# A change to a kernel

A Trainium2 kernel in raw Bass. Each change is traced through the code before it is run; then its result is given, and at the end why.

## The inputs

From the reference program:

~~~python
D_MODEL = 1024
BATCH = 1
SEQ = 1024
DEPTH = 1
HEAD_DIM = 64
N_ATTN_HEADS = 12
ATTN_WIDTH = N_ATTN_HEADS * HEAD_DIM
CONV_CHANNELS = D_MODEL // 4
MIX_WIDTH = ATTN_WIDTH + CONV_CHANNELS
IN_WIDTH = 3 * ATTN_WIDTH + 2 * CONV_CHANNELS
CONV_WIDTH = 31
DILATED_BRANCHES = ((128, 1), (512, 4), (2048, 16))
ATTN_BLOCK = 128
ROPE_THETA = 500000.0
ROPE_DIM = HEAD_DIM // 4
N_EXPERTS = 32
TOP_K = 4
D_FF = D_MODEL
SWIGLU_LIMIT = 7.0
SWIGLU_ALPHA = 1.702
MOE_BLOCK = 128
PLE_DIM = 256
NORM_EPS = 1e-6
kernel_name = "hymba_dilated_conformer_moe_ple_layer"
_drawn_inputs = setup_inputs
def setup_inputs(seed: int = 0) -> dict:
    key = jax.random.key(seed)
    ks = jax.random.split(key, 24)
    f32 = jnp.float32
    nrm = lambda k, shape, scale: jax.random.normal(k, shape, f32) * scale
    gain = lambda k, shape: 1.0 + 0.05 * jax.random.normal(k, shape, f32)
    x = jax.random.normal(ks[0], (BATCH, SEQ, D_MODEL), f32)
    p = jax.random.normal(ks[1], (DEPTH, BATCH, SEQ, PLE_DIM), f32)
    offsets = jax.random.randint(ks[2], (BATCH, 1), 0, 4096, dtype=jnp.int32)
    positions = offsets + jnp.arange(SEQ, dtype=jnp.int32)[None, :]
    return {
        "x": x,
        "p": p,
        "positions": positions,
        "g_mix_pre": gain(ks[3], (DEPTH, D_MODEL)),
        "w_in": nrm(ks[4], (DEPTH, D_MODEL, IN_WIDTH), D_MODEL ** -0.5),
        "w_dw": nrm(ks[5], (DEPTH, CONV_WIDTH, 1, CONV_CHANNELS), CONV_WIDTH ** -0.5),
        "b_dw": nrm(ks[6], (DEPTH, CONV_CHANNELS), 0.01),
        "g_conv_ln": gain(ks[7], (DEPTH, CONV_CHANNELS)),
        "b_conv_ln": nrm(ks[8], (DEPTH, CONV_CHANNELS), 0.01),
        "w_out": nrm(ks[9], (DEPTH, MIX_WIDTH, D_MODEL), MIX_WIDTH ** -0.5),
        "g_mix_post": gain(ks[10], (DEPTH, D_MODEL)),
        "g_ffn_pre": gain(ks[11], (DEPTH, D_MODEL)),
        "w_router": nrm(ks[12], (DEPTH, D_MODEL, N_EXPERTS), D_MODEL ** -0.5),
        "b_router": nrm(ks[13], (DEPTH, N_EXPERTS), 0.01),
        "w_gate_up": nrm(ks[14], (DEPTH, N_EXPERTS, D_MODEL, 2 * D_FF), D_MODEL ** -0.5),
        "b_gate_up": nrm(ks[15], (DEPTH, N_EXPERTS, 2 * D_FF), 0.01),
        "w_down": nrm(ks[16], (DEPTH, N_EXPERTS, D_FF, D_MODEL), D_FF ** -0.5),
        "b_down": nrm(ks[17], (DEPTH, N_EXPERTS, D_MODEL), 0.01),
        "g_ffn_post": gain(ks[18], (DEPTH, D_MODEL)),
        "w_ple": nrm(ks[19], (DEPTH, PLE_DIM, D_MODEL), PLE_DIM ** -0.5),
        "w_ple_gate": nrm(ks[20], (DEPTH, D_MODEL, D_MODEL), D_MODEL ** -0.5),
        "g_ple_post": gain(ks[21], (DEPTH, D_MODEL)),
    }
def setup_inputs(seed=0):
    import zlib
    import numpy as np
    out = dict(_drawn_inputs(seed))
    spreads = {}
    factors = {'b_gate_up': 8.0, 'b_down': 8.0}
    for name, (base, spread) in spreads.items():
        noise = np.random.default_rng([zlib.crc32(name.encode()), seed]).standard_normal(out[name].shape)
        drawn = base * np.exp(spread * noise) if base else spread * noise
        out[name] = __import__('jax').numpy.asarray(drawn.astype(out[name].dtype))
    for name, factor in factors.items():
        out[name] = (out[name] * factor).astype(out[name].dtype)
    return out
~~~

## The kernel

This version passes the check below. Parts that the changes do not touch are left out, as marked.

~~~python
from contextlib import ExitStack
import concourse.bass as bass
from concourse import mybir
P = 128
F32 = mybir.dt.float32
F32R = mybir.dt.float32r
I32 = mybir.dt.int32
U32 = mybir.dt.uint32
ALU = mybir.AluOpType
ACT = mybir.ActivationFunctionType
T = 1024
D = 1024
# ... lines 13 to 21 left out
E = 32
TOPK = 4
DFF = 1024
PLE = 256
EPS = 1e-6
LIMIT = 7.0
ALPHA = 1.702
NEG = -1.0e30
TAIL = 32
GROUPS = P // TAIL
MAX_ITEMS = E + T * TOPK // (P + TAIL + 1)
MAX_BLOCKS = E + T * TOPK // P
PIECES = 12
RAW = 6
HI = 6
LO = 4
# ... lines 38 to 59 left out
def layer(nc, x, p_in, positions, g_mix_pre, w_in, w_dw, b_dw, g_conv_ln, b_conv_ln, w_out, g_mix_post,
# ... lines 61 to 63 left out
    with outer:
        stack = [outer]
        def sb(name, shape, dt=F32):
            return stack[-1].enter_context(nc.sbuf_tensor(name, shape, dt))
        def sem(name):
            return outer.enter_context(nc.semaphore(name))
        bank = outer.enter_context(nc.psum_tensor("bank", [P, 8, 512], F32))
        def banks(b, n=1):
            return bank[:, b:b + n, :].rearrange("p b c -> p (b c)")
# ... lines 73 to 76 left out
        bias_dram = nc.dram_tensor("bias_parts", (E, 2, 3 * D), F32, kind="Internal").ap()
        tab_dram = nc.dram_tensor("item_table", (P, 8), I32, kind="Internal").ap()
        cst = sb("cst", [P, 416 + 8])
        ident = cst[:, 0:128]
# ... lines 81 to 90 left out
        raw = sb("raw", [P, RAW, 4, 512])
# ... lines 92 to 109 left out
        S = [sb(f"S{i}", [P, T]) for i in range(4)]
# ... lines 111 to 158 left out
        first = early.take(E)
# ... lines 160 to 170 left out
        stack.append(moe)
        whi = sb("whi", [P, HI, 4, 512], F32R)
        wlo = sb("wlo", [P, LO, 4, 512], F32R)
# ... lines 174 to 189 stand in the diff
        ids = sb("ids", [P, 1], I32)
        ids_t = sb("ids_t", [P, 1], I32)
        one_r = sb("one_r", [P, P], F32R)
# ... lines 193 to 202 stand in the diff
        outer.enter_context(fin)
        stack.append(fin)
        wpg = raw[:, 0:4].rearrange("p a b c -> p (a b c)").rearrange("p (k n) -> p k n", k=KD)
        wpl = raw[:, 4].rearrange("p b c -> p (b c)").rearrange("p (k n) -> p k n", k=2)
        ptile = conv[:].rearrange("p c (t n) -> p (c t) n", n=PLE)
        pl = sb("pl", [P, NT, D])
        h2T = [sb(f"h2T{i}", [P, KD, P]) for i in range(2)]
        pT = [sb(f"pT{i}", [P, 2, P]) for i in range(2)]
        yg = [sb(f"yg{i}", [P, TOPK, D]) for i in range(2)]
        gfp = sb("gfp", [P, D])
        gpp = sb("gpp", [P, D])
        h2 = [sb("h2_0", [P, D])]
# ... lines 215 to 292 left out
        tab_in = sem("tab_in")
        stage3_end = sem("stage3_end")
        raw_in = [sem(f"raw_in{i}") for i in range(RAW)]
# ... lines 296 to 302 stand in the diff
        sig_done = sem("sig_done")
        gs_done = sem("gs_done")
        hid_ready = sem("hid_ready")
# ... lines 306 to 309 left out
        y_used = [sem(f"y_used{d}") for d in range(2)]
# ... lines 311 to 315 left out
        xlo_ready = sem("xlo_ready")
        ids_t_in = sem("ids_t_in")
        xgt_in = sem("xgt_in")
        bias_t_in = sem("bias_t_in")
# ... lines 320 to 322 left out
        tail_free = sem("tail_free")
        sums_ready = sem("sums_ready")
        gat_t_ready = sem("gat_t_ready")
        upc_t_ready = sem("upc_t_ready")
        sig_t_done = sem("sig_t_done")
        gs_t_done = sem("gs_t_done")
        hid_t_ready = sem("hid_t_ready")
        htt_done = sem("htt_done")
        ht_ready = sem("ht_ready")
        ytail_ready = sem("ytail_ready")
        ytail_out = sem("ytail_out")
# ... lines 334 to 338 left out
        bias_in = [sem(f"bias_in{k}") for k in range(2)]
        bias_used = [sem(f"bias_used{k}") for k in range(2)]
# ... lines 341 to 360 left out
        EXPERT, ROW, TWO, NTWO, LIVE, BEFORE, START, YROW = range(8)
        ITEM_MAX = {EXPERT: E - 1, ROW: E * T - P, TWO: 1, NTWO: MAX_ITEMS, LIVE: 1, BEFORE: MAX_ITEMS,
                    YROW: (MAX_BLOCKS - 1) * P}
        def read(eng, n, what):
            return eng.value_load(tab[0:1, bass.ds(n * 8 + what, 1)], min_val=0, max_val=ITEM_MAX[what])
        def hold(eng, s, value):
            eng.wait_ge(s, value)
            eng.sem_inc(tick, 1)
# ... lines 369 to 381 left out
        def width(i, c):
# ... lines 383 to 403 left out
            return banks(h) if s > LASTP else banks(2 * c + h)
        def col(v, n):
            return v.rearrange("(k p) -> p k", p=P)
# ... lines 407 to 428 stand in the diff
                self.reg = {f: eng.alloc_register(f"{name}_item{f}") for f in fields}
                self.twos = eng.alloc_register(f"{name}_twos")
                eng.reg_mov(self.twos, 0)
                self.ahead(0)
                if fetches:
                    self.fetched = eng.alloc_register(f"{name}_fetched")
                    eng.reg_mov(self.fetched, 2)
                    with eng.If(self.value(TWO) > 0):
                        eng.reg_mov(self.fetched, 1)
            def ahead(self, n):
                for f in self.fields:
                    self.eng.reg_mov(self.reg[f], read(self.eng, n, f))
            def value(self, f):
                return self.eng.snap(self.reg[f], min_val=0, max_val=ITEM_MAX[f])
            def run(self, body):
                eng = self.eng
                with eng.Fori(0, GROUPS_OF_ITEMS) as o:
                    with eng.If(self.value(LIVE) > 0):
                        with eng.Fori(o * GROUP, o * GROUP + GROUP) as n:
                            live, two = self.value(LIVE), self.value(TWO)
                            k1 = eng.snap(self.twos, min_val=0, max_val=MAX_ITEMS)
                            if self.fetches:
                                self.kf = eng.snap(self.fetched, min_val=1, max_val=MAX_ITEMS + 2)
                            with eng.If(live > 0):
                                with eng.If(two > 0):
                                    body(n, k1, True)
                                    eng.reg_add(self.twos, self.twos, 1)
                                    if self.fetches:
# ... lines 457 to 464 stand in the diff
            for t in range(NT):
                if t >= 2:
                    pool.wait_ge(ffn_dve, F5 * (t - 2) + TOPK)
                for k in range(TOPK):
                    pool.indirect_dma_start(out=yg[t % 2][:, k], out_offset=None, in_=y_dram,
                                            in_offset=bass.IndirectOffsetOnAxis(ap=row_of[:, t, k:k + 1], axis=0)
                                            ).then_inc(yg_in[t % 2], 16)
        def experts_pe(pe):
            def turn_rows(n):
                pe.wait_ge(xg_in, 16 * n + 16)
                pe.wait_ge(xlo_ready, n)
# ... lines 476 to 485 left out
            def turn_hidden(n, j):
                pe.wait_ge(hid_ready, 2 * n + j + 1)
                pe.wait_ge(hlo_ready, 2 * n + j)
                for k in range(4):
                    mm = pe.transpose(banks(HT)[:, k * P:k * P + P], hid[:, k * P:k * P + P], ident)
                mm.then_inc(ht_done, 1)
            def bias_pair(base, block, started):
                for d in range(2):
                    r = slice(TAIL * d, TAIL * d + 2)
                    mm = pe.matmul(banks(base + d), one_r[r, :], bsp[r, block, :], start=not (started and d == 0),
                                   stop=False)
                return mm
            def three(dst, stat_hi, stat_lo, kt, c, w, first, last):
                hi, lo = whi[:, c % HI, w], wlo[:, c % LO, w]
# ... lines 500 to 535 stand in the diff
                        mm = three(banks(2 + d), hhi, hlo, 2 * r + kk, c, 2 * kk + d, False, r == 3 and kk == 1)
                    if r == 3 and d == 0:
                        mm.then_inc(y_done, 1)
                return mm
            def tail_piece(n, k1, c):
                pe.wait_ge(hi_ready, PIECES * n + c + 1)
# ... lines 542 to 544 left out
                if c == 4:
                    pe.wait_ge(sums_ready, 2 * k1)
# ... lines 547 to 562 stand in the diff
                    for kk in range(2):
                        for j in range(GROUPS):
                            mm = pe.matmul(banks(ACC)[j * TAIL:j * TAIL + TAIL, 0:256], htail[:, 2 * r + kk],
# ... lines 566 to 575 stand in the diff
            pe.wait_ge(tab_in, 16)
            pe.wait_ge(bias_zero, 1)
            items = Items(pe, "pe", (LIVE, TWO), True)
            with pe.If(items.value(TWO) > 0):
# ... lines 580 to 582 left out
            def body(n, k1, tail):
                nk1 = k1 + tail
# ... lines 585 to 591 stand in the diff
                for c in range(PIECES):
                    pe.wait_ge(lo_ready, PIECES * n + c + 1)
                    mm = gate_piece(n, c, turns) if c < 8 else down_piece(n, c)
# ... lines 595 to 611 stand in the diff
                            turn_rows(n + 1)
                    if c in (9, 11):
                        with pe.If(nxt2 > 0):
                            tail_piece(n + 1, nk1, c + AHEAD - PIECES - 1)
                            tail_piece(n + 1, nk1, c + AHEAD - PIECES)
            items.run(body)
            pe.transpose(banks(HT)[:, 0:P], ident, ident).then_inc(stage4_end, 1)
# ... lines 619 to 668 left out
        def act_fin(act):
            act.activation(mark[:, 0:1], ident[:, 0:1], ACT.Copy).then_inc(stage4_end, 1)
# ... lines 671 to 731 left out
        def experts_dve(dve, finish_gates):
            def split_lo(n, c):
                dve.wait_ge(hi_ready, PIECES * n + c + 1)
                dve.tensor_tensor(wlo[:, c % LO], raw[:, c % RAW], whi[:, c % HI].bitcast(F32),
                                  ALU.subtract).then_inc(lo_ready, 1)
            def columns(n):
                dve.wait_ge(xhi_ready, n + 1)
# ... lines 739 to 780 stand in the diff
                dve.wait_ge(tail_free, PIECES * k1 + PIECES)
                dve.wait_ge(bias_d_in, 64 * fetched)
                dve.wait_ge(ytail_out, 64 * k1)
                dve.tensor_tensor(ysb_t[:], banks(ACC)[:, 0:256], bias_d[:], ALU.add).then_inc(ytail_ready, 1)
# ... lines 785 to 787 left out
            for c in range(LO):
                split_lo(0, c)
                if c == 1:
                    columns(0)
            dve.wait_ge(stage3_end, 4)
# ... lines 793 to 834 stand in the diff
        def out_dve(dve):
            def combine(t):
# ... lines 837 to 844 left out
            def ffn_var(t):
                st = st5[:, t]
                dve.wait_ge(ffn_act, 2 * t + 1)
                dve.tensor_scalar(st[:, 1:2], st[:, 0:1], 1.0 / D, EPS, ALU.mult, ALU.add).then_inc(ffn_dve, 1)
# ... lines 849 to 865 left out
            def ple_var(t):
                st = st5[:, t]
                dve.wait_ge(ple_act, 2 * t + 1)
                dve.tensor_scalar(st[:, 4:5], st[:, 3:4], 1.0 / D, EPS, ALU.mult, ALU.add).then_inc(ple_dve, 1)
# ... lines 870 to 898 left out
        def _(sp):
# ... lines 900 to 924 left out
            sp.dma_start(bias_all[:, 2 * DFF:3 * DFF], b_down[0]).then_inc(bias_raw_in, 16)
            for g in range(PAIRS):
# ... lines 927 to 934 left out
                if g == 0:
                    sp.wait_ge(bias_hi, 1)
                    sp.dma_start(bias_dram[:, 0, :], bias_top).then_inc(bias_out, 16)
                    sp.wait_ge(bias_lo, 1)
                    sp.dma_start(bias_dram[:, 1, :], bias_all).then_inc(bias_out, 16)
# ... lines 940 to 970 left out
            sp.wait_ge(tab_out, 16)
            sp.dma_start(tab[:], tab_dram.rearrange("(o p) c -> o (p c)", o=1)).then_inc(tab_in, 16)
# ... lines 973 to 984 stand in the diff
            live_r, expert_r = sp.alloc_register("sp_live"), sp.alloc_register("sp_expert")
            two_r, tails_r = sp.alloc_register("sp_two"), sp.alloc_register("sp_tails")
# ... lines 987 to 989 left out
            sp.reg_mov(two_r, read(sp, 0, TWO))
            sp.reg_mov(tails_r, 0)
            with sp.Fori(0, GROUPS_OF_ITEMS) as o:
                with sp.If(sp.snap(live_r, min_val=0, max_val=1) > 0):
                    with sp.Fori(o * GROUP, o * GROUP + GROUP) as n:
                        live = sp.snap(live_r, min_val=0, max_val=1)
                        e = sp.snap(expert_r, min_val=0, max_val=E - 1)
                        with sp.If(live > 0):
                            two = sp.snap(two_r, min_val=0, max_val=1)
                            tails = sp.snap(tails_r, min_val=0, max_val=MAX_ITEMS)
                            def slot_free(c):
                                read_by_tail = sp.snap(tails * PIECES + two * (c + 1), min_val=0, max_val=MAX_ITEMS * PIECES)
                                hold(sp, lo_ready, PIECES * n + c + 1)
                                sp.wait_ge(tail_free, read_by_tail)
# ... lines 1004 to 1009 left out
                            nxt = sp.snap(live_r, min_val=0, max_val=1)
                            with sp.If(nxt > 0):
                                sp.reg_mov(expert_r, read(sp, n + 1, EXPERT))
                                e2 = sp.snap(expert_r, min_val=0, max_val=E - 1)
                                for c in range(RAW):
                                    slot_free(RAW + c)
                                    expert_piece(sp, e2, c, c)
                                    if c in (3, 5):
                                        sp.wait_ge(bias_used[c // 4], n + 1)
                                        bias_rows(e2, c // 4)
                            sp.reg_mov(two_r, sp.snap(two_next, min_val=0, max_val=1))
                            sp.reg_mov(tails_r, sp.snap(tails_next, min_val=0, max_val=MAX_ITEMS))
            all_pieces = sp.snap(read(sp, P - 1, BEFORE) * PIECES, min_val=0, max_val=MAX_ITEMS * PIECES)
# ... lines 1023 to 1028 stand in the diff
            sp.wait_ge(stage4_end, 4)
# ... lines 1030 to 1035 stand in the diff
                load5(t)
            for t in range(NT):
                sp.wait_ge(ple_dve, L5 * t + L5)
# ... lines 1039 to 1044 left out
        def _(pool):
# ... lines 1046 to 1072 left out
            pool.dma_start(ids_t[0:TAIL], list_dram[P:P + TAIL, :]).then_inc(ids_t_in, 16)
# ... lines 1074 to 1077 left out
            pool.indirect_dma_start(out=xg[:], out_offset=None, in_=u2_dram,
                                    in_offset=bass.IndirectOffsetOnAxis(ap=ids[:], axis=0)).then_inc(xg_in, 16)
            pool.wait_ge(ids_t_in, 16)
# ... lines 1081 to 1088 stand in the diff
                               b_down[0, 0, j * 256:j * 256 + 256].partition_broadcast(TAIL)).then_inc(bias_d_in, 16)
            pool.wait_ge(xgt_in, 16)
            pool.wait_ge(bias_t_in, 64)
# ... lines 1092 to 1096 left out
            def prepare(n):
                row = read(pool, n, ROW)
                pool.wait_ge(xt4_done, n)
                pool.dma_start(ids[:], list_dram[bass.ds(row, P), :]).then_inc(ids_in, 16)
                hold(pool, ids_in, 16 * n + 16)
                pool.indirect_dma_start(out=xg[:], out_offset=None, in_=u2_dram,
                                        in_offset=bass.IndirectOffsetOnAxis(ap=ids[:], axis=0)).then_inc(xg_in, 16)
                with pool.If(read(pool, n, TWO) > 0):
                    k = read(pool, n, NTWO)
                    e = read(pool, n, EXPERT)
                    hold(pool, xtt_done, k)
                    pool.dma_start(ids_t[0:TAIL], list_dram[bass.ds(row + P, TAIL), :]).then_inc(ids_t_in, 16)
                    fetched = pool.snap(k + pool.snap(skew, min_val=1, max_val=2), min_val=1, max_val=MAX_ITEMS + 2)
                    hold(pool, ids_t_in, 16 * fetched)
                    pool.indirect_dma_start(out=xgt[0:TAIL], out_offset=None, in_=u2_dram,
                                            in_offset=bass.IndirectOffsetOnAxis(ap=ids_t[0:TAIL], axis=0)
# ... lines 1113 to 1121 stand in the diff
                        pool.dma_start(bias_d[j * TAIL:j * TAIL + TAIL],
                                       b_down[0, bass.ds(e, 1), j * 256:j * 256 + 256].rearrange("e n -> (e n)")
                                       .partition_broadcast(TAIL)).then_inc(bias_d_in, 16)
            pool.reg_mov(skew, 2)
            with pool.If(read(pool, 0, TWO) > 0):
                pool.reg_mov(skew, 1)
            with pool.Fori(0, GROUPS_OF_ITEMS) as o:
                with pool.If(read(pool, o * GROUP + 1, LIVE) > 0):
                    with pool.Fori(o * GROUP, o * GROUP + GROUP) as n:
                        with pool.If(read(pool, n + 1, LIVE) > 0):
# ... lines 1132 to 1140 left out
        def _(pe):
# ... lines 1142 to 1227 left out
            def fill(s, k0, k1):
# ... lines 1229 to 1232 left out
                base = s % 2 * 4
# ... lines 1234 to 1268 left out
            def turn_u2(t, half):
# ... lines 1270 to 1278 left out
                dst = banks(4 + half) if last else banks(7)
# ... lines 1280 to 1365 left out
        def _(act):
# ... lines 1367 to 1499 left out
            def split_hi(n, c):
                act.wait_ge(raw_in[c % RAW], raw_value(n, c))
                act.activation(whi[:, c % HI], raw[:, c % RAW], ACT.Copy).then_inc(hi_ready, 1)
            def columns(n):
                act.wait_ge(xt4_done, n + 1)
                act.activation(xhi[:].rearrange("p k n -> p (k n)"), banks(XT, 2), ACT.Copy).then_inc(xhi_ready, 1)
            def tail_columns(k1):
# ... lines 1507 to 1525 stand in the diff
                for d in range(2):
                    act.wait_ge(y_done, n + 1) if d == 0 else act.wait_ge(w_free, PIECES * n + PIECES)
                    act.activation(ysb[:, d * 512:d * 512 + 512], banks(2 + d), ACT.Copy).then_inc(y_used[d], 1)
                act.wait_ge(y_used[1], n + 1)
                act.dma_start(y_dram[bass.ds(row, P), :], ysb[:]).then_inc(y_out, 16)
            def tail_rows_out(k1, row):
                act.wait_ge(ytail_ready, k1 + 1)
                for j in range(GROUPS):
                    act.dma_start(y_dram[bass.ds(row + P, TAIL), j * 256:j * 256 + 256],
                                  ysb_t[j * TAIL:j * TAIL + TAIL]).then_inc(ytail_out, 16)
            act.wait_ge(out_done, NT)
            for c in range(HI):
                split_hi(0, c)
                if c == 4:
                    columns(0)
            act.activation(mark3, ident[:, 0:1], ACT.Copy).then_inc(stage3_end, 1)
# ... lines 1542 to 1544 left out
            items = Items(act, "act", (LIVE, TWO))
            with act.If(items.value(TWO) > 0):
                tail_columns(0)
# ... lines 1548 to 1584 stand in the diff
                        items.ahead(n + 1)
                        nxt, nxt2 = items.value(LIVE), items.value(TWO)
                    if tail and c == 9:
                        tail_rows_out(k1, row)
            items.run(body)
            act_fin(act)
        @block.vector
        def _(dve):
            dve.wait_ge(cst_in, 16)
            dve.wait_ge(vec_in, 32)
            def stat_x(t):
                dve.wait_ge(x_stat, t + 1)
                dve.tensor_scalar(stat[:, 24 + t:25 + t], stat[:, t:t + 1], 1.0 / D, EPS, ALU.mult, ALU.add).then_inc(x_var, 1)
# ... lines 1598 to 1623 left out
            for turn, dst in ((0.0, rs), (0.25, rc)):
# ... lines 1625 to 1637 left out
                dve.tensor_scalar(dst[:], dst[:], turn * TWO_PI, PI_IN, ALU.add, ALU.min).then_inc(angle_step, 1)
# ... lines 1639 to 1657 left out
            def rotate(g, m):
                dst = (qT, kT)[m][g % 2]
                dve.wait_ge(swap_in, 64 * (2 * g + m + 1))
                dve.tensor_tensor(dst[:], qsw[:], sinT[:], ALU.mult).then_inc(rot_step, 1)
                dve.wait_ge(rot_step, 2 * g + m + 1)
                dve.wait_ge(cos_part, 2 * g + m + 1)
                dve.tensor_tensor(dst[:], dst[:], rotc[:], ALU.add).then_inc(qk_ready, 1)
# ... lines 1665 to 1727 left out
            for s in range(LASTP):
# ... lines 1729 to 1738 left out
                if s == MEAN:
                    for half in range(2):
                        dve.wait_ge(ln_pe, half + 1)
                        for c in range(2):
                            src = conv[:, c, half * 512:half * 512 + 512]
# ... lines 1744 to 1768 left out
            def mix_var(t):
                st = st3[:, t % 2]
                dve.wait_ge(a3, A3 * t + 2)
                dve.tensor_scalar(st[:, 1:2], st[:, 0:1], 1.0 / D, EPS, ALU.mult, ALU.add).then_inc(norm3, 1)
# ... lines 1773 to 1784 left out
            def h_var(t):
                st = st3[:, t % 2]
                dve.wait_ge(a3, A3 * t + 4)
                dve.tensor_scalar(st[:, 4:5], st[:, 3:4], 1.0 / D, EPS, ALU.mult, ALU.add).then_inc(norm3, 1)
# ... lines 1789 to 1947 left out
    half = _ROPE_DIM // 2
# ... lines 1949 to 1980 left out
~~~

## The check

Each version is built for the chip and then run in the instruction-level simulator with its race detector on. The run must end, and the outputs must be finite and agree with the reference within bounds. A version can fail by a data race, a semaphore race, a deadlock, NaN or inf, wrong values, a read of memory that it has not written, or a refusal by the build. The simulator fills memory that was never written with NaN and refuses most reads of bytes that still belong to an earlier tile.

## Change 1, to the kernel above

~~~diff
--- before.py
+++ after.py
@@ -174,16 +174,15 @@
         hhi = sb("hhi", [P, KD, P], F32R)
         hlo = sb("hlo", [P, KD, P], F32R)
         ysb = sb("ysb", [P, D])
-        sums = sb("sums", [P, 256])
-        gat = sb("gat", [P, 512])
+        gat = sb("gat", [P, D])
         upc = sb("upc", [P, 512])
-        sig = sb("sig", [P, 512])
+        sig = sb("sig", [P, D])
         hid = sb("hid", [P, 512])
         ysb_t = sb("ysb_t", [P, 256])
         mark = sb("mark", [P, 1])
         xg = sb("xg", [P, D])
         xgt = sb("xgt", [P, D])
-        bias_t = sb("bias_t", [P, 2, 2, P])
+        bias_t = sb("bias_t", [P, 2, 256])
         bias_d = sb("bias_d", [P, 256])
         xhi = sb("xhi", [P, KD, P], F32R)
         xlo = sb("xlo", [P, KD, P], F32R)
@@ -193,10 +192,10 @@
         bsp = sb("bsp", [P, 3, 512], F32R)
         xt = sb("xt", [P, KD, TAIL])
         htail = sb("htail", [P, KD, TAIL])
-        gat_t = sb("gat_t", [P, P])
-        upc_t = sb("upc_t", [P, P])
-        sig_t = sb("sig_t", [P, P])
-        hid_t = sb("hid_t", [P, P])
+        gat_t = sb("gat_t", [P, 256])
+        upc_t = sb("upc_t", [P, 256])
+        sig_t = sb("sig_t", [P, 256])
+        hid_t = sb("hid_t", [P, 256])
         stack.pop()
         moe.close()
         fin = ExitStack()
@@ -296,7 +295,7 @@
         hi_ready = sem("hi_ready")
         lo_ready = sem("lo_ready")
         w_free = sem("w_free")
-        gate_done = sem("gate_done")
+        up_done = sem("up_done")
         table_set = sem("table_set")
         gu_used = sem("gu_used")
         gat_ready = sem("gat_ready")
@@ -407,22 +406,17 @@
         def expert_piece(sp, e, c, slot):
             dst = raw[:, slot]
             if c < 8:
-                half, p = c // 4, c % 4
-                rows = w_gate_up[0, bass.ds(e, 1), p * 256:p * 256 + 256, :].rearrange(
+                g, p = c // 4, c % 4
+                rows = w_gate_up[0, bass.ds(e, 1), p * 256:p * 256 + 256, g * DFF:g * DFF + DFF].rearrange(
                     "e (k p) n -> p (e k) n", p=P)
-                parts = dst.rearrange("p (k g) n -> p g k n", g=2)
-                for g in range(2):
-                    sp.dma_start(parts[:, g], rows[:, :, g * DFF + half * 512:g * DFF + half * 512 + 512]
-                                 ).then_inc(raw_in[slot], 16)
+                sp.dma_start(dst.rearrange("p (k d) n -> p k (d n)", k=2), rows).then_inc(raw_in[slot], 16)
             else:
                 r = c - 8
                 rows = w_down[0, bass.ds(e, 1), r * 256:r * 256 + 256, :].rearrange(
                     "e (k p) n -> p (e k) n", p=P)
                 sp.dma_start(dst.rearrange("p (k d) n -> p k (d n)", k=2), rows).then_inc(raw_in[slot], 16)
         def raw_value(n, c):
-            first = 32
-            second = 32 if c % RAW < 2 else 16
-            return n * (first + second) + (first if c < RAW else first + second)
+            return 32 * n + 16 * (c // RAW + 1)
         class Items:
             def __init__(self, eng, name, fields, fetches=False):
                 self.eng, self.fields, self.fetches = eng, fields, fetches
@@ -457,8 +451,8 @@
                                         eng.reg_add(self.fetched, self.fetched, 1)
                                 with eng.Else():
                                     body(n, k1, False)
-        def gate_base(half):
-            return 0 if half else 2
+        def gate_base(g):
+            return 0 if g else 2
         XT, SUM, HT, ACC = 4, 5, 6, 7
         AHEAD = 4
         def pool_fin(pool):
@@ -500,36 +494,42 @@
                 pe.matmul(dst, stat_hi[:, kt], hi, start=first, stop=False)
                 pe.matmul(dst, stat_lo[:, kt], hi, start=False, stop=False)
                 return pe.matmul(dst, stat_hi[:, kt], lo, start=False, stop=last)
+            def gate_part(n, c, half):
+                g, p = c // 4, c % 4
+                base = gate_base(g)
+                if p == 0 and half == 0:
+                    if g == 0:
+                        pe.wait_ge(xlo_ready, n + 1)
+                        pe.wait_ge(y_used[0], n)
+                    else:
+                        pe.wait_ge(gu_used, 2 * n)
+                if p == 0 and half == 1:
+                    if g == 0:
+                        pe.wait_ge(bias_in[0], 32 * n + 32)
+                        pe.wait_ge(y_used[1], n)
+                    mm = bias_pair(base, g, True)
+                    if g == 1:
+                        mm.then_inc(bias_used[0], 1)
+                for k in range(2):
+                    mm = three(banks(base + half), xhi, xlo, 2 * p + k, c, 2 * k + half,
+                               p == 0 and half == 0 and k == 0, p == 3 and k == 1)
+                return mm
             def gate_piece(n, c, turns):
-                half, p = c // 4, c % 4
-                base = gate_base(half)
-                if c == 0:
-                    pe.wait_ge(xlo_ready, n + 1)
-                    pe.wait_ge(y_used[0], n)
-                if c == 4:
-                    pe.wait_ge(gu_used, 2 * n)
-                for g in range(2):
-                    if c == 6 and g == 1:
-                        turns()
-                    if p == 0 and g == 1:
-                        if half == 0:
-                            pe.wait_ge(bias_in[0], 32 * n + 32)
-                            pe.wait_ge(y_used[1], n)
-                        mm = bias_pair(base, half, True)
-                        if half == 1:
-                            mm.then_inc(bias_used[0], 1)
-                    for k in range(2):
-                        mm = three(banks(base + g), xhi, xlo, 2 * p + k, c, 2 * k + g,
-                                   p == 0 and g == 0 and k == 0, p == 3 and k == 1)
-                    if p == 3 and g == 0:
-                        mm.then_inc(gate_done, 1)
-                return mm
+                if c == 6:
+                    gate_part(n, 6, 0)
+                    pe.wait_ge(lo_ready, PIECES * n + 8)
+                    gate_part(n, 7, 0).then_inc(up_done, 1)
+                if c == 7:
+                    turns()
+                if c < 6:
+                    gate_part(n, c, 0)
+                return gate_part(n, c, 1)
             def down_piece(n, c):
                 r = c - 8
                 pe.wait_ge(hlo_ready, 2 * n + r // 2 + 1)
                 if r == 0:
                     pe.wait_ge(bias_in[1], 32 * n + 32)
-                    pe.wait_ge(gu_used, 2 * n + 1)
+                    pe.wait_ge(gat_ready, n + 1)
                     bias_pair(2, 2, False).then_inc(bias_used[1], 1)
                 for d in range(2):
                     for kk in range(2):
@@ -547,16 +547,15 @@
                     pe.wait_ge(xlo_ready, n + 1)
                 if c == 8:
                     pe.wait_ge(sums_ready, 2 * k1 + 1)
-                if c in (8, 10):
-                    pe.wait_ge(ht_ready, 2 * k1 + c // 2 - 3)
+                if c == 8:
+                    pe.wait_ge(ht_ready, k1 + 1)
                 if c < 8:
-                    half, p = c // 4, c % 4
-                    piece = raw[:, c % RAW].rearrange("p (k g) n -> p k g n", g=2)
+                    g, p = c // 4, c % 4
+                    piece = raw[:, c % RAW].rearrange("p (k d) n -> p k (d n)", k=2)
                     for k in range(2):
                         for j in range(GROUPS):
-                            mm = pe.matmul(banks(SUM if half else ACC)[j * TAIL:j * TAIL + TAIL, 0:256]
-                                           .rearrange("m (g n) -> m g n", g=2), xt[:, 2 * p + k],
-                                           piece[:, k, :, j * P:j * P + P],
+                            mm = pe.matmul(banks(SUM if g else ACC)[j * TAIL:j * TAIL + TAIL, 0:256], xt[:, 2 * p + k],
+                                           piece[:, k, j * 256:j * 256 + 256],
                                            start=(p == 0 and k == 0), stop=(p == 3 and k == 1))
                 else:
                     r = c - 8
@@ -566,10 +565,12 @@
                                            raw[:, c % RAW, 2 * kk + j // 2, j % 2 * 256:j % 2 * 256 + 256],
                                            start=(r == 0 and kk == 0), stop=(r == 3 and kk == 1))
                 mm.then_inc(tail_free, 1)
-            def turn_tail_hidden(k1, half):
-                hold(pe, hid_t_ready, 2 * k1 + half + 1)
-                hold(pe, ht_ready, 2 * k1 + half)
-                pe.transpose(banks(XT)[:, 0:P], hid_t[:], ident).then_inc(htt_done, 1)
+            def turn_tail_hidden(k1):
+                hold(pe, hid_t_ready, k1 + 1)
+                hold(pe, ht_ready, k1)
+                for s in range(2):
+                    mm = pe.transpose(banks(XT)[:, s * P:s * P + P], hid_t[:, s * P:s * P + P], ident)
+                mm.then_inc(htt_done, 1)
             turn_rows(0)
             pe.transpose(banks(7)[:, 0:P], ident, ident).then_inc(stage3_end, 1)
             pe.wait_ge(stage3_end, 4)
@@ -585,7 +586,6 @@
                 def turns():
                     turn_hidden(n, 0)
                     if tail:
-                        turn_tail_hidden(k1, 1)
                         pe.wait_ge(sums_ready, 2 * k1 + 2)
                     with pe.If(nxt2 > 0):
                         turn_tail_rows(n + 1, items.kf + tail)
@@ -595,17 +595,17 @@
                     mm.then_inc(w_free, 1)
                     if c == 8:
                         turn_hidden(n, 1)
-                    if tail and c == 1:
-                        turn_tail_hidden(k1, 0)
+                    if tail and c == 4:
+                        turn_tail_hidden(k1)
                     if tail and c in (1, 3, 5, 7):
                         tail_piece(n, k1, c + AHEAD - 1)
                         tail_piece(n, k1, c + AHEAD)
                     if c == 4:
                         items.ahead(n + 1)
                         nxt, nxt2 = items.value(LIVE), items.value(TWO)
-                    if c == 8:
+                    if c == 7:
                         if tail:
-                            hold(pe, ht_ready, 2 * k1 + 2)
+                            hold(pe, ht_ready, k1 + 1)
                         with pe.If(nxt2 > 0):
                             hold(pe, xt_ready, nk1 + 1)
                         with pe.If(nxt > 0):
@@ -739,42 +739,50 @@
                 dve.tensor_tensor(xlo[:].rearrange("p k n -> p (k n)"), banks(XT, 2),
                                   xhi[:].rearrange("p k n -> p (k n)").bitcast(F32),
                                   ALU.subtract).then_inc(xlo_ready, 1)
-            def gate_part(n, half):
-                dve.wait_ge(gate_done, 2 * n + half + 1)
+            def gate_clamp(n):
+                dve.wait_ge(w_free, PIECES * n + 4)
+                dve.wait_ge(hid_ready, 2 * n)
+                dve.wait_ge(gs_done, n)
+                dve.tensor_scalar(gat[:], banks(gate_base(0), 2), LIMIT, None, ALU.min).then_inc(gat_ready, 1)
+            def gate_product(n):
+                dve.wait_ge(sig_done, n + 1)
+                dve.tensor_tensor(sig[:], gat[:], sig[:], ALU.mult).then_inc(gs_done, 1)
+            def up_half(n, half):
+                if half == 0:
+                    dve.wait_ge(up_done, n + 1)
+                else:
+                    dve.wait_ge(w_free, PIECES * n + 8)
                 dve.wait_ge(hid_ready, 2 * n + half)
-                dve.tensor_scalar(gat[:], banks(gate_base(half)), LIMIT, None, ALU.min).then_inc(gat_ready, 1)
-                dve.wait_ge(w_free, PIECES * n + 4 * half + 4)
-                dve.tensor_scalar(upc[:], banks(gate_base(half) + 1), LIMIT, -LIMIT, ALU.min, ALU.max).then_inc(gu_used, 1)
-            def gated(n, half):
-                dve.wait_ge(sig_done, 2 * n + half + 1)
-                dve.tensor_tensor(sig[:], gat[:], sig[:], ALU.mult).then_inc(gs_done, 1)
-                dve.wait_ge(gs_done, 2 * n + half + 1)
+                dve.tensor_scalar(upc[:], banks(gate_base(1) + half), LIMIT, -LIMIT, ALU.min, ALU.max).then_inc(gu_used, 1)
+                dve.wait_ge(gs_done, n + 1)
                 dve.wait_ge(gu_used, 2 * n + half + 1)
                 dve.wait_ge(ht_done, 2 * n + half)
-                dve.scalar_tensor_tensor(out=hid[:], in0=upc[:], scalar=1.0, in1=sig[:],
+                dve.scalar_tensor_tensor(out=hid[:], in0=upc[:], scalar=1.0, in1=sig[:, half * 512:half * 512 + 512],
                                          op0=ALU.add, op1=ALU.mult).then_inc(hid_ready, 1)
             def hidden(n, half):
                 dve.wait_ge(hhi_ready, 2 * n + half + 1)
                 dve.tensor_tensor(hlo[:, 4 * half:4 * half + 4].rearrange("p k n -> p (k n)"), banks(HT),
                                   hhi[:, 4 * half:4 * half + 4].rearrange("p k n -> p (k n)").bitcast(F32),
                                   ALU.subtract).then_inc(hlo_ready, 1)
-            def tail_first(k1, half, fetched):
-                if half == 0:
-                    dve.wait_ge(bias_t_in, 64 * fetched)
-                dve.wait_ge(tail_free, PIECES * k1 + 4 * half + 4)
-                dve.wait_ge(hid_t_ready, 2 * k1 + half)
-                dve.tensor_tensor(sums[:].rearrange("p (g n) -> p g n", g=2),
-                                  banks(SUM if half else ACC)[:, 0:256].rearrange("p (g n) -> p g n", g=2),
-                                  bias_t[:, :, half], ALU.add).then_inc(sums_ready, 1)
-                dve.wait_ge(sums_ready, 2 * k1 + half + 1)
-                dve.tensor_scalar(gat_t[:], sums[:, 0:P], LIMIT, None, ALU.min).then_inc(gat_t_ready, 1)
-                dve.tensor_scalar(upc_t[:], sums[:, P:2 * P], LIMIT, -LIMIT, ALU.min, ALU.max).then_inc(upc_t_ready, 1)
-            def tail_gated(k1, half):
-                dve.wait_ge(sig_t_done, 2 * k1 + half + 1)
+            def tail_gate(k1, fetched):
+                dve.wait_ge(bias_t_in, 64 * fetched)
+                dve.wait_ge(tail_free, PIECES * k1 + 4)
+                dve.wait_ge(hid_t_ready, k1)
+                dve.tensor_tensor(gat_t[:], banks(ACC)[:, 0:256], bias_t[:, 0], ALU.add).then_inc(sums_ready, 1)
+                dve.wait_ge(sums_ready, 2 * k1 + 1)
+                dve.tensor_scalar(gat_t[:], gat_t[:], LIMIT, None, ALU.min).then_inc(gat_t_ready, 1)
+            def tail_up(k1):
+                dve.wait_ge(tail_free, PIECES * k1 + 8)
+                dve.wait_ge(hid_t_ready, k1)
+                dve.tensor_tensor(upc_t[:], banks(SUM)[:, 0:256], bias_t[:, 1], ALU.add).then_inc(sums_ready, 1)
+                dve.wait_ge(sums_ready, 2 * k1 + 2)
+                dve.tensor_scalar(upc_t[:], upc_t[:], LIMIT, -LIMIT, ALU.min, ALU.max).then_inc(upc_t_ready, 1)
+            def tail_gated(k1):
+                dve.wait_ge(sig_t_done, k1 + 1)
                 dve.tensor_tensor(sig_t[:], gat_t[:], sig_t[:], ALU.mult).then_inc(gs_t_done, 1)
-                dve.wait_ge(gs_t_done, 2 * k1 + half + 1)
-                dve.wait_ge(upc_t_ready, 2 * k1 + half + 1)
-                dve.wait_ge(htt_done, 2 * k1 + half)
+                dve.wait_ge(gs_t_done, k1 + 1)
+                dve.wait_ge(upc_t_ready, k1 + 1)
+                dve.wait_ge(htt_done, k1)
                 dve.scalar_tensor_tensor(out=hid_t[:], in0=upc_t[:], scalar=1.0, in1=sig_t[:],
                                          op0=ALU.add, op1=ALU.mult).then_inc(hid_t_ready, 1)
             def tail_rows(k1, fetched):
@@ -793,42 +801,47 @@
             dve.wait_ge(tab_in, 16)
             items = Items(dve, "dve", (LIVE, TWO), True)
             with dve.If(items.value(TWO) > 0):
-                tail_first(0, 0, 1)
+                tail_gate(0, 1)
             finish_gates()
             def body(n, k1, tail):
                 nk1 = k1 + tail
                 for c in range(PIECES):
-                    if tail and c == 8:
-                        tail_rows(k1, items.kf)
-                    if tail and c == 5:
-                        tail_gated(k1, 1)
-                    if c in (3, 7):
-                        gate_part(n, c // 4)
-                    if c in (5, 7):
-                        gated(n, c // 7)
-                    if c == 8:
-                        hidden(n, 1)
+                    if c == 3:
+                        gate_clamp(n)
+                    if tail and c == 4:
+                        tail_up(k1)
+                        tail_gated(k1)
+                    if c == 4:
+                        gate_product(n)
                     if c == 5:
                         items.ahead(n + 1)
                         nxt, nxt2 = items.value(LIVE), items.value(TWO)
-                    if c + LO < PIECES:
+                    if c in (6, 7):
+                        up_half(n, c - 6)
+                    if tail and c == 8:
+                        tail_rows(k1, items.kf)
+                    if c == 8:
+                        hidden(n, 1)
+                    if c < 5:
                         dve.wait_ge(w_free, PIECES * n + c + 1)
                         split_lo(n, c + LO)
-                    else:
+                    if c in (6, 7, 8):
+                        dve.wait_ge(w_free, PIECES * n + c)
+                        split_lo(n, c + LO - 1)
+                    if c == 6:
+                        hidden(n, 0)
+                    if c >= 9:
                         with dve.If(nxt > 0):
                             if c == 9:
                                 columns(n + 1)
-                            dve.wait_ge(w_free, PIECES * n + c + 1)
-                            split_lo(n + 1, c + LO - PIECES)
-                    if c == 5:
-                        hidden(n, 0)
-                    if tail and c == 0:
-                        tail_gated(k1, 0)
-                    if tail and c == 4:
-                        tail_first(k1, 1, None)
+                            dve.wait_ge(w_free, PIECES * n + c)
+                            split_lo(n + 1, c + LO - PIECES - 1)
+                            if c == 11:
+                                dve.wait_ge(w_free, PIECES * n + PIECES)
+                                split_lo(n + 1, LO - 1)
                     if c == 11:
                         with dve.If(nxt2 > 0):
-                            tail_first(nk1, 0, items.kf + tail)
+                            tail_gate(nk1, items.kf + tail)
             items.run(body)
             dve.memset(gat[:, 0:1], 0.0).then_inc(stage4_end, 1)
             dve.wait_ge(stage4_end, 4)
@@ -973,12 +986,17 @@
             sp.wait_ge(tab_in, 16)
             sp.wait_ge(stage3_end, 4)
             def bias_rows(e, k):
-                width, blocks = (DFF, slice(0, 2)) if k == 0 else (512, slice(2, 3))
                 for d in range(2):
-                    lo = 2 * DFF * k + d * width
-                    sp.dma_start(bsp[TAIL * d:TAIL * d + 2, blocks, :].rearrange("t b n -> t (b n)").bitcast(F32),
-                                 bias_dram[bass.ds(e, 1), :, lo:lo + width].rearrange("e t n -> (e t) n")
-                                 ).then_inc(bias_in[k], 16)
+                    r = slice(TAIL * d, TAIL * d + 2)
+                    if k == 0:
+                        dst = bsp[r, 0:2, :]
+                        src = bias_dram[bass.ds(e, 1), :, 0:2 * DFF].rearrange(
+                            "e t (g h n) -> h (e t) g n", g=2, h=2)[d]
+                    else:
+                        dst = bsp[r, 2, :]
+                        src = bias_dram[bass.ds(e, 1), :, 2 * DFF + d * 512:2 * DFF + d * 512 + 512].rearrange(
+                            "e t n -> (e t) n")
+                    sp.dma_start(dst.bitcast(F32), src).then_inc(bias_in[k], 16)
             sp.wait_ge(bias_zero, 1)
             for k in range(2):
                 bias_rows(0, k)
@@ -1023,6 +1041,7 @@
             all_tails = sp.snap(read(sp, P - 1, NTWO) * PIECES, min_val=0, max_val=MAX_ITEMS * PIECES)
             hold(sp, lo_ready, all_pieces)
             hold(sp, tail_free, all_tails)
+            rows_stored = sp.snap(read(sp, P - 1, NTWO) * 64, min_val=0, max_val=MAX_ITEMS * 64)
             sp.dma_start(ptile, p_in[0, 0].rearrange("(t p) n -> p t n", p=P)).then_inc(p5_in, 16)
             sp.dma_start(wpl, w_ple[0].rearrange("(k p) n -> p k n", p=P)).then_inc(p5_in, 16)
             sp.dma_start(wpg, w_ple_gate[0].rearrange("(k p) n -> p k n", p=P)).then_inc(wpg_in, 16)
@@ -1030,6 +1049,7 @@
             sp.dma_start(gfp[:], g_ffn_post[0].partition_broadcast(P)).then_inc(gain5_in, 16)
             def load5(t):
                 sp.dma_start(h2[t % 4][:], h1_dram[t * P:t * P + P, :]).then_inc(h5_in[t % 4], 16)
+            hold(sp, ytail_out, rows_stored)
             load5(0)
             sp.dma_start(gpp[:], g_ple_post[0].partition_broadcast(P)).then_inc(gain5_in, 16)
             for t in range(1, 4):
@@ -1081,8 +1101,8 @@
             pool.indirect_dma_start(out=xgt[0:TAIL], out_offset=None, in_=u2_dram,
                                     in_offset=bass.IndirectOffsetOnAxis(ap=ids_t[0:TAIL], axis=0)).then_inc(xgt_in, 16)
             for j in range(GROUPS):
-                pool.dma_start(bias_t[j * TAIL:j * TAIL + TAIL].rearrange("p g h n -> p (g h) n"),
-                               b_gate_up[0, 0].rearrange("(g h j n) -> j (g h) n", g=2, h=2, j=GROUPS)[j]
+                pool.dma_start(bias_t[j * TAIL:j * TAIL + TAIL],
+                               b_gate_up[0, 0].rearrange("(g j n) -> j g n", g=2, j=GROUPS)[j]
                                .partition_broadcast(TAIL)).then_inc(bias_t_in, 16)
             for j in range(GROUPS):
                 pool.dma_start(bias_d[j * TAIL:j * TAIL + TAIL],
@@ -1113,9 +1133,9 @@
                                             ).then_inc(xgt_in, 16)
                     hold(pool, sums_ready, 2 * k)
                     for j in range(GROUPS):
-                        pool.dma_start(bias_t[j * TAIL:j * TAIL + TAIL].rearrange("p g h n -> p (g h) n"),
+                        pool.dma_start(bias_t[j * TAIL:j * TAIL + TAIL],
                                        b_gate_up[0, bass.ds(e, 1), :].rearrange(
-                                           "e (g h j n) -> j (e g h) n", g=2, h=2, j=GROUPS)[j]
+                                           "e (g j n) -> j (e g) n", g=2, j=GROUPS)[j]
                                        .partition_broadcast(TAIL)).then_inc(bias_t_in, 16)
                     hold(pool, ytail_ready, k)
                     for j in range(GROUPS):
@@ -1507,19 +1527,20 @@
                 act.wait_ge(xtt_done, k1 + 1)
                 act.activation(xt[:].rearrange("p k n -> p (k n)"), banks(SUM)[:, 0:KD * TAIL],
                                ACT.Copy).then_inc(xt_ready, 1)
-            def sigmoid(n, half):
-                act.wait_ge(gat_ready, 2 * n + half + 1)
+            def sigmoid(n):
+                act.wait_ge(gat_ready, n + 1)
                 act.activation(sig[:], gat[:], ACT.Sigmoid, scale=ALPHA).then_inc(sig_done, 1)
             def hidden(n, half):
                 act.wait_ge(ht_done, 2 * n + half + 1)
                 act.activation(hhi[:, 4 * half:4 * half + 4].rearrange("p k n -> p (k n)"), banks(HT),
                                ACT.Copy).then_inc(hhi_ready, 1)
-            def tail_sigmoid(k1, half):
-                act.wait_ge(gat_t_ready, 2 * k1 + half + 1)
+            def tail_sigmoid(k1):
+                act.wait_ge(gat_t_ready, k1 + 1)
                 act.activation(sig_t[:], gat_t[:], ACT.Sigmoid, scale=ALPHA).then_inc(sig_t_done, 1)
-            def tail_hidden(k1, half):
-                act.wait_ge(htt_done, 2 * k1 + half + 1)
-                act.activation(htail[:, 4 * half:4 * half + 4].rearrange("p k n -> p (k n)"), banks(XT)[:, 0:P],
+            def tail_hidden(k1):
+                act.wait_ge(htt_done, k1 + 1)
+                act.activation(htail[:].rearrange("p (j s) m -> p s j m", s=2),
+                               banks(XT)[:, 0:2 * P].rearrange("p (s j m) -> p s j m", s=2, j=GROUPS),
                                ACT.Copy).then_inc(ht_ready, 1)
             def rows_out(n, row):
                 act.wait_ge(y_out, 16 * n)
@@ -1548,37 +1569,34 @@
             def body(n, k1, tail):
                 nk1 = k1 + tail
                 for c in range(PIECES):
-                    if tail and c == 2:
-                        tail_hidden(k1, 0)
-                    if c == 7:
-                        with act.If(nxt2 > 0):
-                            tail_columns(nk1)
+                    if tail and c == 5:
+                        tail_hidden(k1)
                     if c == 0:
                         act.wait_ge(table_set, n)
                         act.activation(mark[:], ident[:, 0:1], ACT.Sigmoid).then_inc(table_set, 1)
-                    if c == 7:
-                        sigmoid(n, 1)
-                    if tail and c == 5:
-                        tail_sigmoid(k1, 1)
                     if c in (6, 8):
                         hidden(n, c // 8)
-                    if tail and c == 6:
-                        tail_hidden(k1, 1)
+                    if c == 6:
+                        with act.If(nxt2 > 0):
+                            tail_columns(nk1)
                     if c == 11:
                         rows_out(n, row)
                     if c + HI < PIECES:
                         act.wait_ge(w_free, PIECES * n + c + 1)
                         split_hi(n, c + HI)
+                    elif c == 7:
+                        with act.If(nxt > 0):
+                            act.wait_ge(w_free, PIECES * n + c + 1)
+                            split_hi(n + 1, c + HI - PIECES)
+                            columns(n + 1)
                     else:
                         with act.If(nxt > 0):
                             act.wait_ge(w_free, PIECES * n + c + 1)
                             split_hi(n + 1, c + HI - PIECES)
-                            if c == 8:
-                                columns(n + 1)
                     if c == 3:
-                        sigmoid(n, 0)
+                        sigmoid(n)
                     if tail and c == 0:
-                        tail_sigmoid(k1, 0)
+                        tail_sigmoid(k1)
                     if c == 8:
                         row = read(act, n, YROW)
                     if c == 4:
~~~

### Trace

1. The hunks, in order.
 - SBUF: `sums` goes; `gat` and `sig` become [P, D]; `bias_t` becomes [P, 2, 256]; the four tail buffers become 256 wide.
 - `gate_done` becomes `up_done`.
 - `expert_piece`: c 0-3 are all gate columns and c 4-7 all up columns, in one DMA each. `raw_value` follows.
 - PE: `gate_part`, reordered pieces 6 and 7, `down_piece` waits on `gat_ready`. Tail pieces use 256 columns, with one `turn_tail_hidden` after c 4. `turn_rows` moves to c 7.
 - DVE: `gate_clamp`, `gate_product`, `up_half`, `tail_gate`, `tail_up`, and a new `split_lo` schedule.
 - SP: `bias_rows` layout and a hold on `ytail_out`.
 - Pool: `bias_t` layout.
 - ACT: one sigmoid per item, one `tail_hidden`, `columns` at c 7.

2. Space. `sums` frees 1 KiB; `gat` and `sig` add 2 KiB each; four tail buffers add 512 B each; `bias_t` is unchanged. Net growth is 5 KiB per partition. The other allocations are left out, so no total can be formed.

3. Piece load. `dst` is [P, 4, 512] seen as [P, 2, 1024]; `rows` is [P, 2, 1024]. The pattern is the one used for `w_down`. Each slot gets +16 twice per item: item 0 c 0 gives 16, c 6 gives 32, item 1 c 0 gives 48. `raw_value` returns 16, 32, 48. `three` uses w = 2*k + half, which picks row block k and columns half*512. Matches.

4. Bias. `"e t (g h n) -> h (e t) g n"`[d] gives [2, 2, 512]: both terms, gate and up, columns d*512. It goes to `bsp[r, 0:2]`. `bias_pair(base, g, True)` adds `bsp[32d:32d+2, g]` to bank base+d. With started true, d = 0 accumulates and d = 1 starts. It runs after the first half-0 matmuls started bank base, so its first write is an accumulation there. `bias_used[0]` fires at g = 1, after the g = 0 read in PE order. Correct.

5. Is any gate bank overwritten early? Gates use banks 2 and 3, up uses 0 and 1. At c 0, half 0 waits `y_used[0]` n, and half 1 waits `y_used[1]` n before `bias_pair`. At c 4 `gu_used` 2n means both earlier up reads are done. `down_piece` restarts banks 2 and 3 after `gat_ready` n+1, and the single clamp reads both banks. Closed.

6. Reordered pieces 6 and 7. PE runs (6,0), waits `lo_ready` 12n+8, runs (7,0) with `up_done`, then (6,1) with `w_free` 12n+7. The c 7 trip does `turns()`, then (7,1). DVE made lo 7 at its c 3, before `up_half(n,0)` at c 6, so the wait is satisfiable. `turn_hidden(n,0)` needs `hid_ready` 2n+1, from DVE c 6, which needs `up_done` and `gs_done` n+1. There is no cycle. DVE reads bank 0 while PE writes bank 1: different banks, which the Trainium skill's PSUM page says do not collide.

7. `split_lo`, four slots. c 0..4 make pieces 4..8 after `w_free` 1..5. c 6, 7, 8 make 9, 10, 11 after `w_free` 6, 7, 8, whose slots held 5, 6, 7. c 9 makes next piece 0 after 9 (slot 0 held 8); c 10 makes 1 after 10; c 11 makes 2 after 11, then 3 after 12. Each occupant is released first, and no piece is skipped. PE down piece 9 needs lo 10, made at c 6. `split_lo(n,11)` follows `hidden(n,1)`, which needs PE c 8 only. No cycle.

8. ACT. c 6 splits next piece 0 after `w_free` 7 (whi slot 0 held piece 6). c 7 splits piece 1 after 8, then `columns(n+1)` waits `xt4_done`, from PE after c 7, when all reads of `xhi` are over. Before it, at c 6, `hidden(n,0)` and `tail_columns` wait for PE's `turns`. PE's tail pieces 10 and 11 need hi 12, split at ACT c 5. All earlier, so ACT advances.

9. Gate buffers. `gate_clamp` waits `hid_ready` 2n and `gs_done` n, so `gat` has been read. ACT's `sig` write follows `gat_ready` n+1, which follows the last `hid` read of `sig`. `gate_product` waits `sig_done` n+1; `up_half` waits `gs_done` and its own `gu_used`, the same-engine waits the Vector page says are needed. `hid` waits `ht_done` 2n+half. Closed.

10. Tail chain. `tail_gate(k1)` brings `sums_ready` to 2k1+1, `tail_up` to 2k1+2. Both in-place clamps wait for their sum. Piece 8 waits 2k1+1 before reusing bank 7; piece 4 waits 2k1 for bank 5. For tail 0: PE finishes pieces 6 and 7 after c 3, DVE c 4 runs `tail_up` and `tail_gated` with ACT's sigmoid from c 0. PE's hold on `hid_t_ready` 1 after c 4 is then met. ACT's `tail_hidden` at c 5 gives `ht_ready` 1, which piece 8 needs after PE c 5. Ends without a cycle.

11. Tail indices. `hid_t` row j*32+m holds hidden columns j*256 to j*256+255. Transpose s puts column j*256+s*128+p at [p, s*128+j*32+m]. The ACT copy sends (s, j, m) to `htail` index 2j+s, exactly contraction block 2j+s. Down tile `2 * r + kk` agrees. `bias_t` "(g j n) -> j g n" gives gate and up for the same 256 columns.

12. Banks 4 and 5 are shared. `turn_tail_hidden` writes bank 4 after PE has seen `xlo_ready` n+1 at c 0. `turns` waits `sums_ready` 2k1+2 before bank 5 is rewritten. `turn_rows(n+1)` at c 7 comes after `ht_ready` k1+1 and `xt_ready` nk1+1. Could the ACT copy still be reading? Those holds cover it.

13. Pool. `hold(pool, sums_ready, 2 * k)` covers both reads of `bias_t`, since `tail_up` is the second. The row gather for n+1 precedes that hold, so PE's `xgt_in` wait is not blocked by it. `bias_d` waits `ytail_ready` k, reached at DVE c 8 of the earlier tail item.

14. Final overlay. Wider buffers move `ysb_t` relative to the final-stage tensors. SP now holds `ytail_out` at 64 times the tail count before `load5(0)`; every store adds 4 × 16, so the count is met exactly. Other final buffers, and what orders the `ysb` store, lie in omitted lines; `ysb` itself does not move unless tensors before it did, and none grew.

15. Forecast. No fault appears in the counts, layouts or order. The riskiest new access is the up read of bank 0 while pieces 6 and 7 still run, closed by `up_done` on the last half-0 matmul; next is `turn_rows` on banks 4 and 5, closed by its holds. Space and the final overlay stay unproved; a pass is expected.

Verdict before the run: it passes the check (chance of passing: 80 in 100).

### Result

The version passed the check. It also gave the right result on a Trainium2 chip.

## Why change 1 passed

A near version failed with a data race:

~~~text
RaceCondition: Single-core race (core 0)
WRITE(h2_1) without proper synchronization with prior op READ(ysb_t) that updates ytail_out to 464, but this WRITE only waited on ytail_out >= 448. Both are SDMA packets (numbered per (queue, engine) ring, over the whole run, in the order their producers registered them): prior is packets on HWDGE queue of Activation (qActDynamicHW) engines 0,1,2,3,4,5,6,7,8,9,10,11,12,13,14,15 (#66 on engine 0); current is packets on HWDGE queue of SP (qSPDynamicHW) engines 0,1,2,3,4,5,6,7,8,9,10,11,12,13,14,15 (#723 on engine 0): different DMA queues, and nothing but a waited semaphore orders packets across  [cut]
[cut]
~~~

From that version to this one:

~~~diff
--- before.py
+++ after.py
@@ -1042,4 +1042,5 @@
             hold(sp, lo_ready, all_pieces)
             hold(sp, tail_free, all_tails)
+            rows_stored = sp.snap(read(sp, P - 1, NTWO) * 64, min_val=0, max_val=MAX_ITEMS * 64)
             sp.dma_start(ptile, p_in[0, 0].rearrange("(t p) n -> p t n", p=P)).then_inc(p5_in, 16)
             sp.dma_start(wpl, w_ple[0].rearrange("(k p) n -> p k n", p=P)).then_inc(p5_in, 16)
@@ -1049,4 +1050,5 @@
             def load5(t):
                 sp.dma_start(h2[t % 4][:], h1_dram[t * P:t * P + P, :]).then_inc(h5_in[t % 4], 16)
+            hold(sp, ytail_out, rows_stored)
             load5(0)
             sp.dma_start(gpp[:], g_ple_post[0].partition_broadcast(P)).then_inc(gain5_in, 16)
~~~

The place nearest to breaking is the reuse of `ysb_t` by the final stage. `tail_rows_out` stores `ysb_t` from ACT's queue in four DMAs, each adding 16 to `ytail_out`. SP later loads `h2` tiles in `load5`. After the buffer changes, `h2_1` overlaps `ysb_t`, as the near version's message shows: WRITE(h2_1) against READ(ysb_t).

Without the two added lines, SP's write was covered only to `ytail_out >= 448`, while the read in question raises it to 464. 448 is 64 × 7, and 464 is that plus one store of 16, so the unordered read is the first store of an eighth tail. The message says that different DMA queues are ordered only by a waited semaphore; the Trainium skill's DMA page agrees that DMAs are unordered without the completion semaphore.

In this version `rows_stored` is `NTWO * 64` read from row `P - 1`, and `hold(sp, ytail_out, rows_stored)` stands before `load5(0)`. SP issues in program order, so every `h2` load follows the last store's completion. The value is exact if that row holds the total count of tails, as `all_tails` on the same field also assumes.

Both added lines differ between the two versions and nothing else does, so they are what removed the race.

The trace in hindsight. Step 14 decided it: it names the hold on `ytail_out` before `load5(0)` and recounts 4 × 16 = 64 per tail, which the message's 448 and 464 fit.

Step 7's numbers all stand: pieces 4 to 8 are made at c 0 to 4, pieces 9 to 11 at c 6 to 8, and the next item's pieces 0 to 3 at c 9 to 11, each after its slot's occupant is released. Step 15 is loose: it ranks bank 0 first, while the near run shows the `ysb_t` overlay was the real risk. 

Steps 2 and 14 rested on left-out lines; the result settles the space total and the overlay in the simulator.

To carry over. When a change resizes buffers whose space a later stage reuses, check that each later DMA write waits for the full completion count of the earlier stage's last DMA reads, above all when the two are issued from different queues.
